# A change to a kernel

A Trainium2 kernel in Tile for eight cores. Each change is traced through the code before it is run; then its result is given, and at the end why.

## The inputs

From the reference program:

~~~python
D_MODEL = 1024
BATCH = 1
SEQ = 256
DEPTH = 2
HEAD_DIM = 64
MIX_WIDTH = D_MODEL
MOBA_HEADS = 6
MLSTM_HEADS = 4
SWA_Q_HEADS = 6
SWA_KV_HEADS = 2
MOBA_WIDTH = MOBA_HEADS * HEAD_DIM
MLSTM_WIDTH = MLSTM_HEADS * HEAD_DIM
SWA_Q_WIDTH = SWA_Q_HEADS * HEAD_DIM
SWA_KV_WIDTH = SWA_KV_HEADS * HEAD_DIM
MOBA_BLOCK = 256
MOBA_TOPK = 3
MOBA_Q_CHUNK = 64
MLSTM_CHUNK = 64
CONV_WIDTH = 4
SWA_WINDOW = 128
ROPE_THETA = 10000.0
D_FF = 4 * D_MODEL
NORM_EPS = 1e-6
IN_SPLITS = (MOBA_WIDTH, MOBA_WIDTH, MOBA_WIDTH, SWA_Q_WIDTH, SWA_KV_WIDTH, SWA_KV_WIDTH, 2 * MLSTM_WIDTH, MLSTM_WIDTH, MLSTM_WIDTH, MLSTM_HEADS, MLSTM_HEADS)
IN_WIDTH = sum(IN_SPLITS)
kernel_name = 'hybrid_moba_mlstm_swa_block'
_drawn_inputs = setup_float32
def setup_float32(seed: int = 0) -> dict:
    key = jax.random.key(0)
    ks = jax.random.split(key, 17)
    f32 = jnp.float32
    def nrm(k, shape, scale):
        return jax.random.normal(k, shape, f32) * scale
    return {
        'x': nrm(ks[0], (BATCH, SEQ, D_MODEL), 1.0),
        'ln1': 1.0 + nrm(ks[1], (DEPTH, D_MODEL), 0.02),
        'w_in': nrm(ks[2], (DEPTH, D_MODEL, IN_WIDTH), D_MODEL ** -0.5),
        'conv_w': nrm(ks[3], (DEPTH, CONV_WIDTH, 2 * MLSTM_WIDTH), CONV_WIDTH ** -0.5),
        'conv_b': nrm(ks[4], (DEPTH, 2 * MLSTM_WIDTH), 0.02),
        'igate_b': nrm(ks[5], (DEPTH, MLSTM_HEADS), 0.1),
        'fgate_b': jnp.linspace(3.0, 6.0, MLSTM_HEADS, dtype=f32)[None] + nrm(ks[6], (DEPTH, MLSTM_HEADS), 0.1),
        'mlstm_norm': 1.0 + nrm(ks[7], (DEPTH, MLSTM_HEADS, HEAD_DIM), 0.02),
        'moba_q_norm': 1.0 + nrm(ks[8], (DEPTH, HEAD_DIM), 0.02),
        'moba_k_norm': 1.0 + nrm(ks[9], (DEPTH, HEAD_DIM), 0.02),
        'swa_q_norm': 1.0 + nrm(ks[10], (DEPTH, HEAD_DIM), 0.02),
        'swa_k_norm': 1.0 + nrm(ks[11], (DEPTH, HEAD_DIM), 0.02),
        'swa_sinks': nrm(ks[12], (DEPTH, SWA_Q_HEADS), 1.0),
        'w_out': nrm(ks[13], (DEPTH, MIX_WIDTH, D_MODEL), MIX_WIDTH ** -0.5),
        'ln2': 1.0 + nrm(ks[14], (DEPTH, D_MODEL), 0.02),
        'w_up': nrm(ks[15], (DEPTH, D_MODEL, D_FF), D_MODEL ** -0.5),
        'w_down': nrm(ks[16], (DEPTH, D_FF, D_MODEL), D_FF ** -0.5),
    }
def setup_float32(seed=0):
    import zlib
    import numpy as np
    out = dict(_drawn_inputs(seed))
    spreads = {}
    factors = {'conv_b': 4.236,
     'igate_b': 64.0,
     'mlstm_norm': 4.718,
     'moba_q_norm': 8.0,
     'moba_k_norm': 8.0,
     'swa_q_norm': 8.0,
     'swa_k_norm': 8.0,
     'swa_sinks': 57.353}
    for name, (base, spread) in spreads.items():
        noise = np.random.default_rng([zlib.crc32(name.encode()), seed]).standard_normal(out[name].shape)
        drawn = base * np.exp(spread * noise) if base else spread * noise
        out[name] = __import__('jax').numpy.asarray(drawn.astype(out[name].dtype))
    for name, factor in factors.items():
        out[name] = (out[name] * factor).astype(out[name].dtype)
    return out
def setup_inputs():
    return {k: jnp.asarray(v).astype(jnp.bfloat16) for k, v in setup_float32(0).items()}
~~~

## The kernel

This version passes the check below. Parts that the changes do not touch are left out, as marked.

~~~python
import numpy as np
import ml_dtypes
from concourse import mybir
import concourse.bass as bass
BF = mybir.dt.bfloat16
F16 = mybir.dt.float16
F32 = mybir.dt.float32
ACT = mybir.ActivationFunctionType
ALU = mybir.AluOpType
AX = mybir.AxisListType
G = [list(range(8))]
NEG = -1.0e30
EPS = 1e-6
def input_shard_spec():
    cores = ("core_a", "core_b", "hbm")
    return {
        "w_out": (None, None, cores),
        "w_up": (None, None, cores),
        "w_down": (None, cores, None),
    }
def _consts():
    p = np.arange(128)[:, None]
    f = np.arange(128)[None, :]
    causal = np.where(f <= p, 0.0, NEG)
    strict = np.where(f > p, 0.0, NEG)
    drop_t = np.where(p <= f, 0.0, -NEG)
    zeros = np.zeros((128, 128))
    bits = lambda a: a.astype(ml_dtypes.bfloat16).view(np.uint16)
    inv = (np.float32(10000.0) ** (-np.arange(0, 64, 2, dtype=np.float32) / np.float32(64))).astype(np.float32)
    ang = np.arange(256, dtype=np.float32)[:, None] * inv[None, :]
    cos, sin = np.cos(ang).T, np.sin(ang).T
    cs = np.concatenate([np.concatenate([cos] * 4), np.concatenate([-sin, sin, -sin, sin])], 1)
    rope = cs.astype(np.float16).view(np.uint16)
    other = np.zeros((128, 512), np.uint16)
    rows = []
    for c in range(8):
        if c < 3:
            m = np.concatenate([causal, zeros, causal], 1)
        elif c < 6:
            m = np.concatenate([causal, strict, causal], 1)
        else:
            m = np.concatenate([drop_t, zeros, drop_t], 1)
        rows.append(np.concatenate([rope if c < 6 else other, bits(m)], 1))
    return np.stack(rows).reshape(8 * 128, 896).view(ml_dtypes.bfloat16)
def kernel(tc, ins, outs):
    nc = tc.nc
    out = outs[0]
    V, S, P, T, SY = nc.vector, nc.scalar, nc.gpsimd, nc.tensor, nc.sync
    pid = nc.partition_id()
    only = "this arm runs only on the cores whose index gives a value in this range"
    aj = nc.s_assert_within(pid + 0, 0, 5, skip_runtime_bounds_check_because=only)
    bj = nc.s_assert_within(pid + 0, 0, 2, skip_runtime_bounds_check_because=only)
    sj = nc.s_assert_within(pid - 3, 0, 2, skip_runtime_bounds_check_because=only)
    mj = nc.s_assert_within(pid - 6, 0, 1, skip_runtime_bounds_check_because=only)
    d_cst = nc.inline_tensor(_consts(), name="ccst")
    ORD = tc.manual_schedule(engines={mybir.EngineType.SP, mybir.EngineType.PE})
    ORD.__enter__()
    def after(inst, target):
        tc.add_manual_dep(inst.ins, target.ins.name, mybir.DependencyInfo(mybir.DependencyClass.Sync, mybir.DependencyReason.DATA), reason="keep the DMA engines free for the exchange")
    with tc.sbuf_pool(name="cst", bufs=1) as cp, tc.sbuf_pool(name="act", bufs=1) as ap, tc.psum_pool(name="ps", bufs=7) as pp, tc.psum_pool(name="wps", bufs=1) as wp_:
        def ps(dt=F32):
            return pp.tile([128, 512 if dt == F32 else 1024], dt, tag="ps", name="ps")
        first = tc.manual_schedule(engines={mybir.EngineType.Activation, mybir.EngineType.DVE, mybir.EngineType.Pool})
        first.__enter__()
        xn = cp.tile([128, 2, 1024], BF, name="xn")
        lnr = cp.tile([32, 128], BF, name="lnr")
        S.dma_start(out=xn[:, 0, :], in_=ins["x"][0, 0:128, :])
# ... lines 68 to 70 left out
        S.dma_start(out=lnr[0:16, :], in_=ins["ln1"].rearrange("l (k p) -> (l k) p", p=128))
        S.dma_start(out=lnr[16:32, :], in_=ins["ln2"].rearrange("l (k p) -> (l k) p", p=128))
        wz = cp.tile([128, 512], BF, name="wz")
        V.memset(wz[:], 0.0)
        epsc = cp.tile([128, 1], F32, name="epsc")
        V.memset(epsc[:], EPS)
        vid = V.partition_id()
        early = cp.tile([128, 8], F32, name="early")
        V.memset(early[:, bass.ds(vid, 1)], 0.0)
        ident32 = cp.tile([128, 128], F32, name="ident32")
        P.memset(ident32[:], 0.0)
        P.affine_select(out=ident32[:], in_=ident32[:], compare_op=ALU.not_equal, fill=1.0, base=0, pattern=[[-1, 128]], channel_multiplier=1)
        ident = cp.tile([128, 128], BF, name="ident")
        P.tensor_copy(ident[:], ident32[:])
        ident16 = cp.tile([128, 128], F16, name="ident16")
        P.tensor_copy(ident16[:], ident32[:])
        snkb = cp.tile([128, 4, 6], BF, name="snkb")
        P.memset(snkb[:, :, 0:3], NEG)
        P.dma_start(out=snkb[:, :, 3:6], in_=ins["swa_sinks"].rearrange("l (h j) -> (l h) j", j=3).partition_broadcast(128))
        ones_bf = cp.tile([128, 128], BF, name="ones_bf")
        P.memset(ones_bf[:], 1.0)
        triu = cp.tile([128, 128], BF, name="triu")
        P.affine_select(out=triu[:], in_=ones_bf[:], compare_op=ALU.is_ge, fill=0.0, base=0, pattern=[[1, 128]], channel_multiplier=-1)
        zero32 = cp.tile([128, 256], F32, name="zero32")
        P.memset(zero32[:], 0.0)
        xc = cp.tile([128, 2, 259], BF, name="xc")
        P.memset(xc[:, :, 0:3], 0.0)
        v1 = cp.tile([128, 2, 2, 65], BF, name="v1")
        P.memset(v1[:, :, :, 64:65], 1.0)
        mean8 = cp.tile([8, 128], BF, name="mean8")
        P.memset(mean8[:], 1.0 / 1024)
        avg = cp.tile([128, 1], BF, name="avg")
        P.memset(avg[:], 1.0 / 128)
        lneps = cp.tile([128, 1], F32, name="lneps")
        P.memset(lneps[:], float(np.log(4 * EPS)))
        cbr = cp.tile([128, 2, 128], BF, name="cbr")
        P.memset(cbr[:], 0.0)
        wps = wp_.tile([128, 512], F32, tag="warm", name="warm")
        w_in = [cp.tile([128, 8, 520], BF, name=f"w_in{l}") for l in range(2)]
        w_out = [cp.tile([128, 8, 128], BF, name=f"w_out{l}") for l in range(2)]
        w_up = [cp.tile([128, 8, 512], BF, name=f"w_up{l}") for l in range(2)]
        w_dn = [cp.tile([128, 4, 1024], BF, name=f"w_dn{l}") for l in range(2)]
        gnr = cp.tile([2, 2, 64], BF, name="gnr")
        igb = cp.tile([128, 2, 2, 4], BF, name="igb")
        mln = cp.tile([128, 2, 4, 64], BF, name="mln")
        cwr = cp.tile([8, 2, 128], BF, name="cwr")
        cst = cp.tile([128, 896], BF, name="cst")
        cossin = cst[:, 0:512].bitcast(F16)
        amask = cst[:, 512:896]
        def load_cst(l):
            if l == 0:
                SY.dma_start(out=cst[:], in_=d_cst[bass.ds(pid * 128, 128), :])
        def load_attention(l, first=None):
            src = ins["w_in"][l].rearrange("(k p) n -> p k n", p=128)
            w = w_in[l]
            def ld(k0, k1, c0, c1, off):
                view = src[:, k0:k1, off:off + c1 - c0] if isinstance(off, int) else src[:, k0:k1, bass.ds(off, c1 - c0)]
                i = SY.dma_start(out=w[:, k0:k1, c0:c1], in_=view)
                if first is not None:
                    after(i, first)
            with tc.If(pid < 3) as c1:
                ld(0, 4, 128, 256, bj * 128 + 384)
                ld(4, 8, 128, 256, bj * 128 + 384)
                ld(0, 4, 0, 128, bj * 128)
                ld(4, 8, 0, 128, bj * 128)
                if l == 0:
                    SY.dma_start(out=gnr[:, 0, :], in_=ins["moba_q_norm"][:, :])
                    SY.dma_start(out=gnr[:, 1, :], in_=ins["moba_k_norm"][:, :])
                load_cst(l)
                ld(0, 8, 256, 384, bj * 128 + 768)
            with c1.Else():
                ld(0, 4, 128, 256, 1536)
                ld(4, 8, 128, 256, 1536)
                ld(0, 8, 0, 64, sj * 64 + 1152)
                ld(0, 8, 64, 128, sj * 64 + 1344)
                if l == 0:
                    SY.dma_start(out=gnr[:, 0, :], in_=ins["swa_q_norm"][:, :])
                    SY.dma_start(out=gnr[:, 1, :], in_=ins["swa_k_norm"][:, :])
                load_cst(l)
                ld(0, 8, 256, 384, 1664)
        def load_mlstm(l, first=None):
            src = ins["w_in"][l].rearrange("(k p) n -> p k n", p=128)
            w = w_in[l]
            def ld(k0, k1, c0, c1, off):
                view = src[:, k0:k1, off:off + c1 - c0] if isinstance(off, int) else src[:, k0:k1, bass.ds(off, c1 - c0)]
                i = SY.dma_start(out=w[:, k0:k1, c0:c1], in_=view)
                if first is not None:
                    after(i, first)
            ld(0, 8, 512, 518, mj * 2 + 2816)
            ld(0, 8, 0, 128, mj * 128 + 1792)
            ld(0, 8, 128, 256, mj * 128 + 2048)
            if l == 0:
                SY.dma_start(out=cwr[:], in_=ins["conv_w"].rearrange("l w (q j p) -> (l w) q j p", j=2, p=128)[:, :, bass.ds(mj, 1), :].rearrange("a q j p -> a q (j p)"))
                SY.dma_start(out=cbr[0:2], in_=ins["conv_b"].rearrange("l (q j p) -> l q j p", j=2, p=128)[:, :, bass.ds(mj, 1), :].rearrange("a q j p -> a q (j p)"))
                SY.dma_start(out=igb[:, :, 0, :], in_=ins["igate_b"][:, :].partition_broadcast(128))
                SY.dma_start(out=igb[:, :, 1, :], in_=ins["fgate_b"][:, :].partition_broadcast(128))
            ld(0, 8, 256, 384, mj * 128 + 2304)
            ld(0, 8, 384, 512, mj * 128 + 2560)
            load_cst(l)
            if l == 0:
                SY.dma_start(out=mln[:], in_=ins["mlstm_norm"][:, :, :].partition_broadcast(128))
        def load_w_out(l, first=None):
            src = ins["w_out"][l]
            ds = [
                SY.dma_start(out=w_out[l][:, 0:3, :], in_=src[0:384, :].rearrange("(k p) n -> p k n", p=128)),
                SY.dma_start(out=w_out[l][:, 6:8, :], in_=src[384:640, :].rearrange("(k p) n -> p k n", p=128)),
                SY.dma_start(out=w_out[l][0:64, 3:6, :], in_=src[640:832, :].rearrange("(k p) n -> p k n", p=64)),
                SY.dma_start(out=w_out[l][64:128, 3:6, :], in_=src[832:1024, :].rearrange("(k p) n -> p k n", p=64)),
            ]
            if first is not None:
                for d in ds:
                    after(d, first)
        def load_ffn(l, first=None):
            for k in range(0, 8, 2):
                d = SY.dma_start(out=w_up[l][:, k:k + 2, :], in_=ins["w_up"][l, 128 * k:128 * (k + 2), :].rearrange("(k p) n -> p k n", p=128))
                if first is not None:
                    after(d, first)
            for k in range(4):
                d = SY.dma_start(out=w_dn[l][:, k, :], in_=ins["w_down"][l, 128 * k:128 * (k + 1), :])
                if first is not None:
                    after(d, first)
        def warm(n):
            for _ in range(n):
                T.matmul(wps[:], lhsT=wz[:, 0:128], rhs=wz[:], start=True, stop=True)
        warm(13)
        xsq = ap.tile([128, 1024], BF, name="xsq")
        ms = ap.tile([128, 2], F32, name="ms0")
        dgr = cp.tile([128, 2, 128], F16, name="dgr")
        xsq1 = ap.tile([128, 1024], BF, name="xsq1")
        msp = ap.tile([128, 2, 2], F32, name="msp")
# ... lines 201 to 210 left out
        prm = cp.tile([128, 4, 8], F32, name="prm")
        V.tensor_copy(prm[:], pt[:, 0:32].rearrange("p (a k) -> p a k", a=4))
        gown = cp.tile([128, 4], F32, name="gown")
        V.tensor_copy(gown[:], prm[:, :, bass.ds(vid, 1)].rearrange("p a k -> p (a k)"))
        xT = cp.tile([128, 8, 256], F16, name="xT0")
        for k in range(8):
# ... lines 217 to 219 left out
            if k % 2:
                S.activation(xT[:, k, :], pt[:, 0:256], ACT.Copy, scale=prm[:, 0, k:k + 1])
            else:
                V.tensor_scalar(xT[:, k, :], pt[:, 0:256], prm[:, 0, k:k + 1], None, op0=ALU.mult)
        xo_ = ap.tile([128, 2, 128], BF, name="xo_")
        V.tensor_copy(xo_[:], xn[:, :, bass.ds(vid * 128, 128)])
        first.__exit__(None, None, None)
        big = {(n, h): cp.tile([128, 8, 128], BF, name=f"{n}{h}") for n in ("yall0_", "x1T0_", "pa0_", "xT1_", "yall1_", "x1T1_", "pa1_", "og_") for h in range(2)}
        small = {n: cp.tile([8, 256], BF, name="st" + n) for n in ("x1T0_", "xT1_", "x1T1_")}
        group = tc.collective(replica_groups=G, shared_outs=[t[:] for t in big.values()] + [t[:] for t in small.values()], sems=len(big) + len(small))
        cc = group.__enter__()
        sems = list(cc.sems)
        def gather(src, name, h):
            dst, r = big[name, h], sems.pop()
            inc = cc.remote_dma_broadcast_einops(dst[:], src, remote_sem=r, repeat="R p f -> S p R f")
            return dst, r, inc
        def swap(src, name, h):
            dst, r = big[name, h], sems.pop()
            inc = cc.remote_dma_broadcast_einops(dst[:], src, remote_sem=r, rearrange="R p S f -> S p R f")
            return dst, r, inc
        def arrive(sent):
            dst, r, inc = sent
            cc.wait_inc(r, inc, acquire=[dst[:]])
            return dst
        def send_squares(src, name):
            sq = ap.tile([128, 256], BF, name="sqo")
            mine = ap.tile([1, 256], BF, name="strow")
            for h in range(2):
                st = ps()
                c = slice(128 * h, 128 * h + 128)
                S.activation(sq[:, c], src[:, c], ACT.Square)
                T.matmul(st[0:1, c], lhsT=ones_bf[:, 0:1], rhs=sq[:, c], start=True, stop=True)
                S.copy(mine[:, c], st[0:1, c])
            r = sems.pop()
            inc = cc.remote_dma_broadcast_einops(small[name][:], mine[:], remote_sem=r, repeat="R p f -> S (R p) f")
            return small[name], r, inc
        def power(dst, src, e, **kw):
            S.activation(dst, src, ACT.Ln, **kw)
            S.activation(dst, dst, ACT.Exp, scale=e)
        tab = cp.tile([128, 2, 2, 2, 256], F16, name="tab")
        am = cp.tile([128, 2, 2, 386], BF, name="am")
        gT_ = cp.tile([128, 2, 2, 2], F32, name="gT_")
        perm = cp.tile([128, 128], F16, name="perm")
        bones = cp.tile([128, 128], BF, name="bones")
        def attention_constants():
# ... lines 265 to 270 left out
            gd = ap.tile([2, 2, 2, 128], BF, name="gd")
# ... lines 272 to 276 left out
        def attention_gains(gd):
            pt = ps(BF)
            for q in range(2):
                for i in range(2):
                    T.transpose(pt[:, 4 * q + 2 * i:4 * q + 2 * i + 2], gd[:, q, i, :], ident[0:2, 0:2])
            V.tensor_copy(gT_[:, 1], pt[:, 4:8].rearrange("p (i l) -> p i l", i=2))
            V.tensor_scalar(gT_[:, 0], pt[:, 0:4].rearrange("p (i l) -> p i l", i=2), 0.125, None, op0=ALU.mult)
        def attention_masks():
            P.tensor_copy(am[:, :, :, 0:128].rearrange("p l h s -> p (l h) s"), amask[:, 0:128].unsqueeze(1).to_broadcast([128, 4, 128]))
            P.tensor_copy(am[:, :, :, 129:385].rearrange("p l h s -> p (l h) s"), amask[:, 128:384].unsqueeze(1).to_broadcast([128, 4, 256]))
            for c in (128, 385):
                P.tensor_copy(am[:, :, :, c].rearrange("p l h -> p (l h)"), snkb[:, :, bass.ds(aj, 1)].rearrange("p a j -> p (a j)"))
        def tables(l, q):
            for i in range(2):
                (P if l else V).tensor_scalar(tab[:, l, q, i, :], cossin[:, 256 * i:256 * i + 256], gT_[:, q, i, l:l + 1], None, op0=ALU.mult)
        def replicated_sums(rows):
            rep = ps()
            T.matmul(rep[:, 0:256], lhsT=mean8[:], rhs=rows[:], start=True, stop=True)
            return rep
        def rstd_of(src, shape, name, e=-0.5):
            r = ap.tile(shape, F32, name=name)
            power(r[:], src, e, bias=epsc[:])
            return r
        def natural_sums(rows):
            t = ps()
            for m in range(2):
                T.matmul(t[:, m:m + 1], lhsT=rows[:, 128 * m:128 * m + 128], rhs=mean8[:, 0:1], start=True, stop=True)
            return t[:, 0:2]
        def half_of(xT, k, m):
            return xT[m][:, k, :] if isinstance(xT, list) else xT[:, k, 128 * m:128 * (m + 1)]
        def attention(l, xT, rows, yT, begun):
            W = w_in[l]
# ... lines 309 to 314 left out
            def values(m):
                for k in range(8):
                    T.matmul(pv[:, 128 * m:128 * m + 128], lhsT=half_of(xT, k, m), rhs=W[:, k, 256:384], start=(k == 0), stop=(k == 7))
# ... lines 318 to 331 left out
            qh = ap.tile([128, 2, 256], F16, name="qh")
            qs = ap.tile([128, 2, 256], BF, name="qs")
            ta = ap.tile([128, 2, 256], F16, name="ta")
            tb = ap.tile([128, 2, 256], F16, name="tb")
            ri = ap.tile([128, 2, 256], F16, name="ri")
            rl_ = ap.tile([128, 2, 256], F32, name="rl_")
            qT = ap.tile([128, 2, 256], F16, name="qT")
            rots, ssts = [None, None], [None, None]
            def sums(q):
                if rows is None:
                    S.copy(qh[:, q, :], pq[q][:, 0:256])
                else:
                    V.tensor_tensor(qh[:, q, :], pq[q][:, 0:256], rr[:], op=ALU.mult)
                V.tensor_tensor(qs[:, q, :], qh[:, q, :], qh[:, q, :], op=ALU.mult)
                rots[q] = ps()
                T.matmul(rots[q][:, 0:256], lhsT=perm[:], rhs=qh[:, q, :], start=True, stop=True)
                ssts[q] = ps()
                T.matmul(ssts[q][:, 0:256], lhsT=bones[:], rhs=qs[:, q, :], start=True, stop=True)
            def rinv(q):
                S.activation(rl_[:, q, :], ssts[q][:, 0:256], ACT.Ln, scale=1.0 / 64, bias=epsc[:])
                S.activation(ri[:, q, :], rl_[:, q, :], ACT.Exp, scale=-0.5)
            def rotate(q):
                V.tensor_tensor(ta[:, q, :], qh[:, q, :], tab[:, l, q, 0, :], op=ALU.mult)
                V.tensor_tensor(tb[:, q, :], rots[q][:, 0:256], tab[:, l, q, 1, :], op=ALU.mult)
                V.tensor_tensor(ta[:, q, :], ta[:, q, :], tb[:, q, :], op=ALU.add)
            def norm(q):
                V.tensor_tensor(qT[:, q, :], ta[:, q, :], ri[:, q, :], op=ALU.mult)
# ... lines 359 to 391 left out
            v = ap.tile([128, 2, 128], BF, name="v")
# ... lines 393 to 399 left out
            mx = ap.tile([128, 2, 2], F32, name="mx")
            den = ap.tile([128, 2, 2], F32, name="den")
# ... lines 402 to 410 left out
            for m in range(2):
                n = 128 * (m + 1)
                c = slice(129 * m, 129 * m + n + 1)
                p_ = ap.tile([128, 2, n + 1], BF, name=f"pr{m}")
# ... lines 415 to 418 left out
            for m in range(2):
                d_ = ap.tile([128, 2, 128], BF, name=f"dg{m}")
# ... lines 421 to 424 left out
            for m in range(2):
# ... lines 426 to 430 left out
                p_ = ap.tile([128, 2, n], BF, name=f"pT{m}")
# ... lines 432 to 446 left out
        dcv = cp.tile([128, 2, 8, 128], BF, name="dcv")
        cvc = cp.tile([128, 16], F32, name="cvc")
        def conv_diagonals(l, qs=(0, 1)):
            for q in qs:
                for w in range(4):
                    (P if l else V).tensor_scalar(dcv[:, l, 4 * q + w, :], ident[:], cvc[:, 8 * q + 4 * l + w:8 * q + 4 * l + w + 1], None, op0=ALU.mult)
        def mlstm(l, xT, rows, yT, begun):
            W = w_in[l]
# ... lines 455 to 457 left out
            so = ap.tile([128, 2, 128], F32, name="so")
            vo = [None, None]
            def values(m, k0=0, k1=8):
                if k0 == 0:
                    vo[m] = ps()
                for k in range(k0, k1):
                    T.matmul(vo[m][:, 0:256], lhsT=half_of(xT, k, m), rhs=W[:, k, 256:512], start=(k == 0), stop=(k == 7))
            def gates(m):
                S.activation(v1[:, m, :, 0:64], vo[m][:, 0:128].rearrange("p (h d) -> p h d", h=2), ACT.Copy, scale=one[m])
                S.activation(so[:, m, :], vo[m][:, 128:256], ACT.Tanh, scale=half[m])
            pg = ps()
            def gate_sums(m):
                for k in range(8):
                    T.matmul(pg[:, 6 * m:6 * m + 6], lhsT=half_of(xT, k, m), rhs=W[:, k, 512:518], start=(k == 0), stop=(k == 7))
            pz = []
            def project(q, k0, k1, ms=(0, 1)):
                for k in range(k0, k1):
                    for m in ms:
                        T.matmul(pz[q][:, 128 * m:128 * m + 128], lhsT=W[:, k, 128 * q:128 * q + 128], rhs=half_of(xT, k, m), start=(k == 0), stop=(k == 7))
            def conv_in(q):
                if rows is None:
                    V.tensor_copy(xc[:, q, 3:259], pz[q][:, 0:256])
                else:
                    V.tensor_tensor(xc[:, q, 3:259], pz[q][:, 0:256], rr[:], op=ALU.mult)
# ... lines 482 to 493 left out
            gt = ap.tile([128, 2, 2, 2], F32, name="gt")
# ... lines 495 to 498 left out
            fa = ap.tile([128, 2, 2], F32, name="fa")
            lf = ap.tile([128, 2, 2], F32, name="lf")
# ... lines 501 to 507 left out
            if rows is not None:
                rr = ap.tile([128, 256], F32, name="rrm")
# ... lines 510 to 514 left out
            if rows is not None:
                hs = ap.tile([128, 2], F32, name="hs")
# ... lines 517 to 521 left out
            lf2 = ap.tile([128, 2, 2, 2], BF, name="lf2")
# ... lines 523 to 542 left out
            bn = ap.tile([128, 2, 2], F32, name="bn")
            an = ap.tile([128, 2, 2], F32, name="an")
# ... lines 545 to 551 left out
            qk = ap.tile([128, 2, 256], BF, name="qk")
            th = ap.tile([128, 2, 256], F32, name="th")
            zs = []
            def conv(q):
                z = ps()
                for w in range(4):
                    T.matmul(z[:, 0:256], lhsT=dcv[:, l, 4 * q + w, :], rhs=xc[:, q, w:w + 256], start=(w == 0), stop=False)
                T.matmul(z[:, 0:256], lhsT=cbr[:, q, :], rhs=ident[:, l:l + 1].to_broadcast([128, 256]), start=False, stop=True)
                S.activation(th[:, q, :], z[:, 0:256], ACT.Tanh, scale=0.5)
                zs.append(z)
            mr = []
            mh = ap.tile([128, 2, 2, 256], BF, name="mh")
            def running_max(h):
                ar = ps()
                for m in range(2):
                    T.matmul(ar[:, 128 * m:128 * m + 128], lhsT=an[:, m, h:h + 1].to_broadcast([128, 128]), rhs=ident32[:], start=True, stop=True)
                m_ = ap.tile([128, 256], F32, name=f"mr{h}")
                V.tensor_tensor_scan(m_[:], ar[:, 0:256], zero32[:], 0.0, op0=ALU.max, op1=ALU.max)
                mr.append(m_)
                P.tensor_copy(mh[:, h, 0], m_[:])
                P.tensor_tensor(mh[:, h, 1], m_[:], mh[:, h, 0], op=ALU.subtract)
            wt = [ap.tile([128, 384], F32, name=f"wt{h}") for h in range(2)]
            def weights(h):
                for b in range(2):
                    V.scalar_tensor_tensor(wt[h][:, 128 * b:128 * b + 128], mr[h][:, 128 * b:128 * b + 128], an[:, b, h:h + 1], amask[:, 0:128], op0=ALU.subtract, op1=ALU.max)
                S.activation(wt[h][:, 0:256], wt[h][:, 0:256], ACT.Exp, scale=-1.0)
                S.activation(wt[h][:, 256:384], mr[h][:, 128:256], ACT.Exp, bias=an[:, 0, h:h + 1], scale=-1.0)
            def silu(q):
                V.scalar_tensor_tensor(qk[:, q, :], th[:, q, :], 1.0, zs[q][:, 0:256], op0=ALU.add, op1=ALU.mult)
# ... lines 581 to 593 left out
            fl = ap.tile([128, 2, 2], F32, name="fl")
            def floor_m():
                mp = ps()
                for h in range(2):
                    for m in range(2):
                        for i in range(2):
                            T.matmul(mp[:, 2 * h + m:2 * h + m + 1], lhsT=mh[:, h, i, 128 * m:128 * (m + 1)], rhs=avg[:], start=(i == 0), stop=(i == 1))
                return mp
# ... lines 602 to 622 left out
            yn = ap.tile([128, 2, 2, 64], BF, name="yn")
            u = ap.tile([128, 2, 2, 64], F32, name="u")
            u2 = ap.tile([128, 2, 2, 64], F32, name="u2")
            ug = ap.tile([128, 2, 2, 64], F32, name="ug")
            ssm = ap.tile([128, 2, 2], F32, name="ssm")
            dn = ap.tile([128, 2, 2], F32, name="dn")
            den = ap.tile([128, 2, 2], F32, name="mden")
            gTs = []
            for h in range(2):
                gT = ap.tile([128, 384], BF, name=f"gT{h}")
# ... lines 633 to 635 left out
            def squares(h):
                for m in range(2):
                    V.scalar_tensor_tensor(u2[:, h, m], u[:, h, m], 1.0, u[:, h, m], op0=ALU.mult, op1=ALU.mult, accum_out=ssm[:, h, m:m + 1])
# ... lines 639 to 674 left out
        for l in range(2):
            yT = [ap.tile([128, 128], BF, name=f"yT{l}{m}") for m in range(2)]
# ... lines 677 to 687 left out
            if l == 0:
                pt = ps(BF)
                for m in range(2):
                    T.transpose(pt[:, 128 * m:128 * m + 128], xo_[:, m, :], ident[:])
                xown = cp.tile([128, 256], F32, name="xown0")
                V.tensor_copy(xown[:], pt[:, 0:256])
            halves = [slice(0, 128), slice(128, 256)]
            sent = [gather(yT[h][:], f"yall{l}_", h) for h in range(2)]
            warm(3 if l else 1)
            g2 = gown[:, 2 + l:3 + l]
            xg = ap.tile([128, 256], F32, name="xg")
            P.tensor_scalar(xg[:], xown[:], g2, None, op0=ALU.mult)
            x1b = [ap.tile([128, 128], BF, name=f"x1b{h}") for h in range(2)]
            x1 = ap.tile([128, 256], F32, name="x1")
            xps, sent1 = [], []
            for h in range(2):
                yall = arrive(sent[h])
                xp = ps()
                for k in range(8):
                    T.matmul(xp[:, 0:128], lhsT=w_out[l][:, k, :], rhs=yall[:, k, :], start=(k == 0), stop=(k == 7))
                V.scalar_tensor_tensor(x1b[h][:], xp[:, 0:128], g2, xg[:, halves[h]], op0=ALU.mult, op1=ALU.add)
                sent1.append(gather(x1b[h][:], f"x1T{l}_", h))
                xps.append(xp)
            for h in range(2):
                i = V.tensor_tensor(x1[:, halves[h]], xps[h][:, 0:128], xown[:, halves[h]], op=ALU.add)
            if l == 0:
                with tc.If(pid < 6) as larm:
                    load_attention(1, i)
                with larm.Else():
                    load_mlstm(1, i)
            warm(3)
            sent2 = send_squares(x1, f"x1T{l}_")
            hT = [ap.tile([128, 4, 128], BF, name=f"hT{h}") for h in range(2)]
            rl = [ap.tile([128, 4, 128], BF, name=f"rl{h}") for h in range(2)]
            for h in range(2):
                x1T = arrive(sent1[h])
                for f in range(0, 4, 2):
                    if h == 1 and f == 2:
                        srow = arrive(sent2)
                        if l == 0:
                            rep = replicated_sums(srow)
                            r2 = rstd_of(rep[:, 0:256], [128, 256], "r2", -1.0)
                            ms2 = ap.tile([128, 256], F32, name="ms2")
                            V.tensor_scalar(ms2[:], rep[:, 0:256], EPS, None, op0=ALU.add)
                            xm = ap.tile([128, 256], F32, name="xm")
                            V.tensor_tensor(xm[:], x1[:], ms2[:], op=ALU.mult)
                            r2g = ap.tile([128, 256], F32, name="r2g")
                            S.activation(r2g[:], r2[:], ACT.Copy, scale=gown[:, 1:2])
                        else:
                            rs2 = ap.tile([128, 2], F32, name="rs2")
# ... lines 738 to 740 left out
                            for g in range(2):
                                T.transpose(xt[:, 128 * g:128 * g + 128], x1[:, 128 * g:128 * g + 128], ident32[:])
                            xnat = ap.tile([128, 2, 128], F32, name="xnat")
                            S.copy(xnat[:], xt[:, 0:256].rearrange("p (m d) -> p m d", m=2))
                    t = ps()
                    for g in range(2):
                        for k in range(8):
                            T.matmul(t[:, 128 * g:128 * g + 128], lhsT=w_up[l][:, k, 128 * (f + g):128 * (f + g) + 128], rhs=x1T[:, k, :], start=(k == 0), stop=(k == 7))
                    S.activation(rl[h][:, f:f + 2, :], t[:, 0:256].rearrange("p (g d) -> p g d", g=2), ACT.Relu)
                    V.tensor_tensor(hT[h][:, f:f + 2, :], rl[h][:, f:f + 2, :], rl[h][:, f:f + 2, :], op=ALU.mult)
            pd = [ap.tile([128, 8, 128], BF, name=f"pd{h}") for h in range(2)]
            sent = []
            if l == 0:
                sums = []
                for h in range(2):
                    for j, n in ((0, 2), (2, 2), (4, 2), (6, 1), (7, 1)):
                        t = ps()
                        for g in range(n):
                            for f in range(4):
                                T.matmul(t[:, 128 * g:128 * g + 128], lhsT=w_dn[l][:, f, 128 * (j + g):128 * (j + g) + 128], rhs=hT[h][:, f, :], start=(f == 0), stop=(f == 3))
                        (V.tensor_copy if j in (2, 6) else S.copy)(pd[h][:, j:j + n, :], t[:, 0:128 * n].rearrange("p (j d) -> p j d", j=n))
                    sent.append(swap(pd[h][:], f"pa{l}_", h))
                    if h == 0:
                        for g in range(2):
                            t = ps()
                            T.matmul(t[:, 0:128], lhsT=ident32[:], rhs=xm[:, halves[g]], start=True, stop=False)
                            sums.append(t)
                xb = [ap.tile([128, 128], BF, name=f"xb{h}") for h in range(2)]
                sent1 = []
                for h in range(2):
                    pa = arrive(sent[h])
                    for k in range(8):
                        T.matmul(sums[h][:, 0:128], lhsT=ident[:], rhs=pa[:, k, :], start=False, stop=(k == 7))
                    V.tensor_tensor(xb[h][:], sums[h][:, 0:128], r2g[:, halves[h]], op=ALU.mult)
                    sent1.append(gather(xb[h][:], "xT1_", h))
                    if h == 0:
                        warm(3)
                xown = cp.tile([128, 256], F32, name="xown1")
                for h in range(2):
                    V.tensor_tensor(xown[:, halves[h]], sums[h][:, 0:128], r2[:, halves[h]], op=ALU.mult)
                warm(1)
                xT = [arrive(sent1[0])]
                begun = [ps(), ps()]
                def begin(q, k0, k1):
                    for k in range(k0, k1):
                        T.matmul(begun[q][:, 0:128], lhsT=w_in[1][:, k, 128 * q:128 * q + 128], rhs=xT[0][:, k, :], start=(k == 0), stop=(k == 7))
# ... lines 787 to 789 left out
                begin(0, 4, 8)
                xT.append(arrive(sent1[1]))
                rows = arrive(sent2)
                tick = ap.tile([1, 1], BF, name="tick")
                i = V.tensor_copy(tick[:], xT[1][0:1, 0, 0:1])
                load_w_out(1, i)
                load_ffn(1, i)
            else:
                for m in range(2):
                    for n in range(4):
                        t = ps()
                        for f in range(4):
                            T.matmul(t[:, 0:256], lhsT=hT[m][:, f, :], rhs=w_dn[l][:, f, 256 * n:256 * n + 256], start=(f == 0), stop=(f == 3))
                        (S.copy if n % 2 else V.tensor_copy)(pd[m][:, 2 * n:2 * n + 2, :], t[:, 0:256].rearrange("p (j d) -> p j d", j=2))
                    sent.append(swap(pd[m][:], f"pa{l}_", m))
                yo = [ap.tile([128, 128], BF, name=f"yo{m}") for m in range(2)]
                sent1 = []
                for m in range(2):
                    pa = arrive(sent[m])
                    t = ps()
                    for k in range(8):
                        T.matmul(t[:, 0:128], lhsT=ident[:], rhs=pa[:, k, :], start=(k == 0), stop=(k == 7))
                    V.scalar_tensor_tensor(yo[m][:], t[:, 0:128], rs2[:, m:m + 1], xnat[:, m, :], op0=ALU.mult, op1=ALU.add)
                    sent1.append(gather(yo[m][:], "og_", m))
                    if m == 0:
                        warm(4)
                og = [arrive(sent1[m]) for m in range(2)]
                group.__exit__(None, None, None)
                SY.dma_start(out=out[0, 0:128, :], in_=og[0][:].rearrange("p r f -> p (r f)"))
                S.dma_start(out=out[0, 128:256, :], in_=og[1][:].rearrange("p r f -> p (r f)"))
    ORD.__exit__(None, None, None)
~~~

## The check

Each version is built for the chip and then run in the instruction-level simulator with its race detector on. The run must end, and the outputs must be finite and agree with the reference within bounds. A version can fail by a data race, a semaphore race, a deadlock, NaN or inf, wrong values, a read of memory that it has not written, or a refusal by the build. The simulator fills memory that was never written with NaN and refuses most reads of bytes that still belong to an earlier tile. Tile gives a tile its slot at its first write; tiles of one tag take their slots in the order in which the code first writes them, while other ready work may be reordered; a deadlock over slots is found when the kernel is built. The race detector takes semaphore waits and drains, with what follows from them, as order. Queue order serves between TensorE's matmuls and transposes, except in the row-tile case below; on another engine it does not order a compute instruction's write after an earlier compute instruction's read, whatever the distance. It also counts as data races, when nothing orders them, two engines on one PSUM bank and 32-partition quadrant, reads included; two matmuls from different row tiles of one tiling mode into one bank and quadrant; and two Pool instructions in which different Q7 cores both read or both write the same 16 partitions, the cores being counted from each operand's start partition. A wait on an engine's compute instruction covers its earlier compute instructions. Most reads of SBUF or PSUM bytes last written under another tensor's name are refused, padding included.

## Change 1, to the kernel above

~~~diff
--- before.py
+++ after.py
@@ -16,7 +16,7 @@
     return {
         "w_out": (None, None, cores),
         "w_up": (None, None, cores),
-        "w_down": (None, cores, None),
+        "w_down": (None, None, cores),
     }
 def _consts():
     p = np.arange(128)[:, None]
@@ -109,7 +109,7 @@
         w_in = [cp.tile([128, 8, 520], BF, name=f"w_in{l}") for l in range(2)]
         w_out = [cp.tile([128, 8, 128], BF, name=f"w_out{l}") for l in range(2)]
         w_up = [cp.tile([128, 8, 512], BF, name=f"w_up{l}") for l in range(2)]
-        w_dn = [cp.tile([128, 4, 1024], BF, name=f"w_dn{l}") for l in range(2)]
+        w_dn = [cp.tile([128, 8, 4, 128], BF, name=f"w_dn{l}") for l in range(2)]
         gnr = cp.tile([2, 2, 64], BF, name="gnr")
         igb = cp.tile([128, 2, 2, 4], BF, name="igb")
         mln = cp.tile([128, 2, 4, 64], BF, name="mln")
@@ -120,7 +120,7 @@
         def load_cst(l):
             if l == 0:
                 SY.dma_start(out=cst[:], in_=d_cst[bass.ds(pid * 128, 128), :])
-        def load_attention(l, first=None):
+        def load_attention(l, first=None, part=None):
             src = ins["w_in"][l].rearrange("(k p) n -> p k n", p=128)
             w = w_in[l]
             def ld(k0, k1, c0, c1, off):
@@ -128,6 +128,12 @@
                 i = SY.dma_start(out=w[:, k0:k1, c0:c1], in_=view)
                 if first is not None:
                     after(i, first)
+            if part == 1:
+                with tc.If(pid < 3) as c1:
+                    ld(0, 8, 256, 384, bj * 128 + 768)
+                with c1.Else():
+                    ld(0, 8, 256, 384, 1664)
+                return
             with tc.If(pid < 3) as c1:
                 ld(0, 4, 128, 256, bj * 128 + 384)
                 ld(4, 8, 128, 256, bj * 128 + 384)
@@ -137,7 +143,8 @@
                     SY.dma_start(out=gnr[:, 0, :], in_=ins["moba_q_norm"][:, :])
                     SY.dma_start(out=gnr[:, 1, :], in_=ins["moba_k_norm"][:, :])
                 load_cst(l)
-                ld(0, 8, 256, 384, bj * 128 + 768)
+                if part is None:
+                    ld(0, 8, 256, 384, bj * 128 + 768)
             with c1.Else():
                 ld(0, 4, 128, 256, 1536)
                 ld(4, 8, 128, 256, 1536)
@@ -147,8 +154,9 @@
                     SY.dma_start(out=gnr[:, 0, :], in_=ins["swa_q_norm"][:, :])
                     SY.dma_start(out=gnr[:, 1, :], in_=ins["swa_k_norm"][:, :])
                 load_cst(l)
-                ld(0, 8, 256, 384, 1664)
-        def load_mlstm(l, first=None):
+                if part is None:
+                    ld(0, 8, 256, 384, 1664)
+        def load_mlstm(l, first=None, part=None):
             src = ins["w_in"][l].rearrange("(k p) n -> p k n", p=128)
             w = w_in[l]
             def ld(k0, k1, c0, c1, off):
@@ -156,16 +164,19 @@
                 i = SY.dma_start(out=w[:, k0:k1, c0:c1], in_=view)
                 if first is not None:
                     after(i, first)
-            ld(0, 8, 512, 518, mj * 2 + 2816)
-            ld(0, 8, 0, 128, mj * 128 + 1792)
-            ld(0, 8, 128, 256, mj * 128 + 2048)
+            if part in (None, 0):
+                ld(0, 8, 512, 518, mj * 2 + 2816)
+                ld(0, 8, 0, 128, mj * 128 + 1792)
+            if part in (None, 1):
+                ld(0, 8, 128, 256, mj * 128 + 2048)
             if l == 0:
                 SY.dma_start(out=cwr[:], in_=ins["conv_w"].rearrange("l w (q j p) -> (l w) q j p", j=2, p=128)[:, :, bass.ds(mj, 1), :].rearrange("a q j p -> a q (j p)"))
                 SY.dma_start(out=cbr[0:2], in_=ins["conv_b"].rearrange("l (q j p) -> l q j p", j=2, p=128)[:, :, bass.ds(mj, 1), :].rearrange("a q j p -> a q (j p)"))
                 SY.dma_start(out=igb[:, :, 0, :], in_=ins["igate_b"][:, :].partition_broadcast(128))
                 SY.dma_start(out=igb[:, :, 1, :], in_=ins["fgate_b"][:, :].partition_broadcast(128))
-            ld(0, 8, 256, 384, mj * 128 + 2304)
-            ld(0, 8, 384, 512, mj * 128 + 2560)
+            if part in (None, 2):
+                ld(0, 8, 256, 384, mj * 128 + 2304)
+                ld(0, 8, 384, 512, mj * 128 + 2560)
             load_cst(l)
             if l == 0:
                 SY.dma_start(out=mln[:], in_=ins["mlstm_norm"][:, :, :].partition_broadcast(128))
@@ -185,8 +196,8 @@
                 d = SY.dma_start(out=w_up[l][:, k:k + 2, :], in_=ins["w_up"][l, 128 * k:128 * (k + 2), :].rearrange("(k p) n -> p k n", p=128))
                 if first is not None:
                     after(d, first)
-            for k in range(4):
-                d = SY.dma_start(out=w_dn[l][:, k, :], in_=ins["w_down"][l, 128 * k:128 * (k + 1), :])
+            for c in range(0, 8, 2):
+                d = SY.dma_start(out=w_dn[l][:, c:c + 2].rearrange("p c f n -> p c (f n)"), in_=ins["w_down"][l, 512 * c:512 * (c + 2), :].rearrange("(c p f) n -> p c (f n)", c=2, f=4))
                 if first is not None:
                     after(d, first)
         def warm(n):
@@ -224,7 +235,9 @@
         xo_ = ap.tile([128, 2, 128], BF, name="xo_")
         V.tensor_copy(xo_[:], xn[:, :, bass.ds(vid * 128, 128)])
         first.__exit__(None, None, None)
-        big = {(n, h): cp.tile([128, 8, 128], BF, name=f"{n}{h}") for n in ("yall0_", "x1T0_", "pa0_", "xT1_", "yall1_", "x1T1_", "pa1_", "og_") for h in range(2)}
+        big = {(n, h): cp.tile([128, 8, 128], BF, name=f"{n}{h}") for n in ("yall0_", "x1T0_", "xT1_", "yall1_", "x1T1_", "og_") for h in range(2)}
+        pieces = ((0, 0, 1), (0, 1, 2), (0, 2, 4), (1, 0, 2), (1, 2, 3), (1, 3, 4))
+        big.update({(f"h{l}_{f0}_", h): cp.tile([128, 8, 128 * (f1 - f0)], BF, name=f"h{l}_{f0}_{h}") for l in range(2) for h, f0, f1 in pieces})
         small = {n: cp.tile([8, 256], BF, name="st" + n) for n in ("x1T0_", "xT1_", "x1T1_")}
         group = tc.collective(replica_groups=G, shared_outs=[t[:] for t in big.values()] + [t[:] for t in small.values()], sems=len(big) + len(small))
         cc = group.__enter__()
@@ -232,10 +245,6 @@
         def gather(src, name, h):
             dst, r = big[name, h], sems.pop()
             inc = cc.remote_dma_broadcast_einops(dst[:], src, remote_sem=r, repeat="R p f -> S p R f")
-            return dst, r, inc
-        def swap(src, name, h):
-            dst, r = big[name, h], sems.pop()
-            inc = cc.remote_dma_broadcast_einops(dst[:], src, remote_sem=r, rearrange="R p S f -> S p R f")
             return dst, r, inc
         def arrive(sent):
             dst, r, inc = sent
@@ -685,7 +694,10 @@
             if l == 0:
                 load_w_out(0)
                 load_ffn(0)
-            if l == 0:
+                with tc.If(pid < 6) as larm:
+                    load_attention(1, None, 0)
+                with larm.Else():
+                    load_mlstm(1, None, 0)
                 pt = ps(BF)
                 for m in range(2):
                     T.transpose(pt[:, 128 * m:128 * m + 128], xo_[:, m, :], ident[:])
@@ -693,7 +705,14 @@
                 V.tensor_copy(xown[:], pt[:, 0:256])
             halves = [slice(0, 128), slice(128, 256)]
             sent = [gather(yT[h][:], f"yall{l}_", h) for h in range(2)]
-            warm(3 if l else 1)
+            if l == 0:
+                tick0 = ap.tile([1, 1], BF, name="tick0")
+                i = P.memset(tick0[:], 0.0)
+                with tc.If(pid < 6) as larm:
+                    load_attention(1, i, 1)
+                with larm.Else():
+                    load_mlstm(1, i, 1)
+            warm(1)
             g2 = gown[:, 2 + l:3 + l]
             xg = ap.tile([128, 256], F32, name="xg")
             P.tensor_scalar(xg[:], xown[:], g2, None, op0=ALU.mult)
@@ -709,19 +728,16 @@
                 sent1.append(gather(x1b[h][:], f"x1T{l}_", h))
                 xps.append(xp)
             for h in range(2):
-                i = V.tensor_tensor(x1[:, halves[h]], xps[h][:, 0:128], xown[:, halves[h]], op=ALU.add)
-            if l == 0:
-                with tc.If(pid < 6) as larm:
-                    load_attention(1, i)
-                with larm.Else():
-                    load_mlstm(1, i)
+                V.tensor_tensor(x1[:, halves[h]], xps[h][:, 0:128], xown[:, halves[h]], op=ALU.add)
             warm(3)
             sent2 = send_squares(x1, f"x1T{l}_")
-            hT = [ap.tile([128, 4, 128], BF, name=f"hT{h}") for h in range(2)]
-            rl = [ap.tile([128, 4, 128], BF, name=f"rl{h}") for h in range(2)]
-            for h in range(2):
-                x1T = arrive(sent1[h])
-                for f in range(0, 4, 2):
+            wu = w_up[l][:].rearrange("p k (q f) -> p k f q", f=4)
+            sent = []
+            for h, f0, f1 in pieces:
+                hT = ap.tile([128, 128 * (f1 - f0)], BF, name=f"hT{h}{f0}")
+                if f0 == 0:
+                    x1T = arrive(sent1[h])
+                for f in range(f0, f1):
                     if h == 1 and f == 2:
                         srow = arrive(sent2)
                         if l == 0:
@@ -743,38 +759,30 @@
                             xnat = ap.tile([128, 2, 128], F32, name="xnat")
                             S.copy(xnat[:], xt[:, 0:256].rearrange("p (m d) -> p m d", m=2))
                     t = ps()
-                    for g in range(2):
-                        for k in range(8):
-                            T.matmul(t[:, 128 * g:128 * g + 128], lhsT=w_up[l][:, k, 128 * (f + g):128 * (f + g) + 128], rhs=x1T[:, k, :], start=(k == 0), stop=(k == 7))
-                    S.activation(rl[h][:, f:f + 2, :], t[:, 0:256].rearrange("p (g d) -> p g d", g=2), ACT.Relu)
-                    V.tensor_tensor(hT[h][:, f:f + 2, :], rl[h][:, f:f + 2, :], rl[h][:, f:f + 2, :], op=ALU.mult)
-            pd = [ap.tile([128, 8, 128], BF, name=f"pd{h}") for h in range(2)]
-            sent = []
+                    for k in range(8):
+                        T.matmul(t[:, 0:128], lhsT=wu[:, k, f, :], rhs=x1T[:, k, :], start=(k == 0), stop=(k == 7))
+                    V.scalar_tensor_tensor(hT[:, 128 * (f - f0):128 * (f - f0) + 128], t[:, 0:128], 0.0, t[:, 0:128], op0=ALU.max, op1=ALU.mult)
+                sent.append(gather(hT[:], f"h{l}_{f0}_", h))
+            def arrive_hidden(h):
+                for (hh, f0, f1), g in zip(pieces, sent):
+                    if hh == h:
+                        a = arrive(g)
+                        for f in range(f0, f1):
+                            for c in range(8):
+                                yield (c, f), a[:, c, 128 * (f - f0):128 * (f - f0) + 128]
             if l == 0:
                 sums = []
                 for h in range(2):
-                    for j, n in ((0, 2), (2, 2), (4, 2), (6, 1), (7, 1)):
-                        t = ps()
-                        for g in range(n):
-                            for f in range(4):
-                                T.matmul(t[:, 128 * g:128 * g + 128], lhsT=w_dn[l][:, f, 128 * (j + g):128 * (j + g) + 128], rhs=hT[h][:, f, :], start=(f == 0), stop=(f == 3))
-                        (V.tensor_copy if j in (2, 6) else S.copy)(pd[h][:, j:j + n, :], t[:, 0:128 * n].rearrange("p (j d) -> p j d", j=n))
-                    sent.append(swap(pd[h][:], f"pa{l}_", h))
-                    if h == 0:
-                        for g in range(2):
-                            t = ps()
-                            T.matmul(t[:, 0:128], lhsT=ident32[:], rhs=xm[:, halves[g]], start=True, stop=False)
-                            sums.append(t)
+                    t = ps()
+                    T.matmul(t[:, 0:128], lhsT=ident32[:], rhs=xm[:, halves[h]], start=True, stop=False)
+                    sums.append(t)
                 xb = [ap.tile([128, 128], BF, name=f"xb{h}") for h in range(2)]
                 sent1 = []
                 for h in range(2):
-                    pa = arrive(sent[h])
-                    for k in range(8):
-                        T.matmul(sums[h][:, 0:128], lhsT=ident[:], rhs=pa[:, k, :], start=False, stop=(k == 7))
+                    for n, ((c, f), a) in enumerate(arrive_hidden(h)):
+                        T.matmul(sums[h][:, 0:128], lhsT=w_dn[l][:, c, f, :], rhs=a, start=False, stop=(n == 31))
                     V.tensor_tensor(xb[h][:], sums[h][:, 0:128], r2g[:, halves[h]], op=ALU.mult)
                     sent1.append(gather(xb[h][:], "xT1_", h))
-                    if h == 0:
-                        warm(3)
                 xown = cp.tile([128, 256], F32, name="xown1")
                 for h in range(2):
                     V.tensor_tensor(xown[:, halves[h]], sums[h][:, 0:128], r2[:, halves[h]], op=ALU.mult)
@@ -792,27 +800,21 @@
                 rows = arrive(sent2)
                 tick = ap.tile([1, 1], BF, name="tick")
                 i = V.tensor_copy(tick[:], xT[1][0:1, 0, 0:1])
+                with tc.If(pid < 6) as larm:
+                    pass
+                with larm.Else():
+                    load_mlstm(1, i, 2)
                 load_w_out(1, i)
                 load_ffn(1, i)
             else:
-                for m in range(2):
-                    for n in range(4):
-                        t = ps()
-                        for f in range(4):
-                            T.matmul(t[:, 0:256], lhsT=hT[m][:, f, :], rhs=w_dn[l][:, f, 256 * n:256 * n + 256], start=(f == 0), stop=(f == 3))
-                        (S.copy if n % 2 else V.tensor_copy)(pd[m][:, 2 * n:2 * n + 2, :], t[:, 0:256].rearrange("p (j d) -> p j d", j=2))
-                    sent.append(swap(pd[m][:], f"pa{l}_", m))
                 yo = [ap.tile([128, 128], BF, name=f"yo{m}") for m in range(2)]
                 sent1 = []
                 for m in range(2):
-                    pa = arrive(sent[m])
                     t = ps()
-                    for k in range(8):
-                        T.matmul(t[:, 0:128], lhsT=ident[:], rhs=pa[:, k, :], start=(k == 0), stop=(k == 7))
+                    for n, ((c, f), a) in enumerate(arrive_hidden(m)):
+                        T.matmul(t[:, 0:128], lhsT=a, rhs=w_dn[l][:, c, f, :], start=(n == 0), stop=(n == 31))
                     V.scalar_tensor_tensor(yo[m][:], t[:, 0:128], rs2[:, m:m + 1], xnat[:, m, :], op0=ALU.mult, op1=ALU.add)
                     sent1.append(gather(yo[m][:], "og_", m))
-                    if m == 0:
-                        warm(4)
                 og = [arrive(sent1[m]) for m in range(2)]
                 group.__exit__(None, None, None)
                 SY.dma_start(out=out[0, 0:128, :], in_=og[0][:].rearrange("p r f -> p (r f)"))
~~~

### Trace

1. Hunks, in order.
 - `w_down` is sharded by columns, so a core holds [2, 4096, 128].
 - `w_dn` becomes [128, 8, 4, 128], still 8192 bytes per partition.
 - `load_attention` and `load_mlstm` gain `part`. `load_ffn` fills `w_dn` in four DMAs of 1024 rows.
 - `big` loses `pa0_` and `pa1_` and gains twelve `h…` tiles. `swap` goes.
 - Layer-1 `w_in` loads are split over three places, one tied to a Pool memset of `tick0`. `warm` counts change.
 - The hidden loop runs over `pieces` with new `hT` tiles. `rl` and `pd` go, and the square becomes one VectorE instruction.
 - Down projections read gathered hidden tiles through `arrive_hidden`.

2. Do the `w_dn` rows match the hidden units? The source is `"(c p f) n -> p c (f n)"` with c=2, f=4, so p=128. For c=0, partition 0 gets rows 0 to 3. For global c=7, partition 127, f=3, the row is 512·7+4·127+3 = 4095. On the up side, `rearrange("p k (q f) -> p k f q", f=4)` makes `wu[:, k, f, q]` local column 4q+f, which is global unit 512·core+4q+f. The gather puts core c at `a[:, c, …]`. Both sides name unit 512c+4q+f. The stationary operand steps 4 bf16 elements along the free dimension and keeps one partition dimension, so its layout is consistent.

3. Do gather shapes and semaphores agree? The widths of `pieces` are 1, 1, 2, 2, 1, 1 blocks, and each destination is [128, 8, 128·width]. `big` holds 12+12 = 24 entries and `small` 3, so `sems` is 27. Pops: six pairs of ordinary gathers (12), six hidden gathers in each of two layers (12), and one pop per `small` entry (3). The call using `xT1_` lies in the partly omitted part, but its tile and name are unchanged. Each semaphore belongs to one transfer, so no later increment can satisfy an earlier wait.

4. Does each consumer wait for its piece? `arrive_hidden(0)` walks pieces 0, 1, 2 and yields 8, 8 and 16 pairs: f=0, f=1, then f=2,3. `arrive_hidden(1)` yields 16, 8, 8. Both give 32, so `n == 31` is the true last. Every piece is gathered before the first such wait in program order, on every core, so no cross-core cycle forms. `wait_inc(..., acquire=[dst[:]])` precedes the matmuls that read the tile.

5. The layer-0 accumulator: `sums[h]` begins with `ident32` times `xm`, start=True, and 32 matmuls follow with start=False. The two halves occupy different live PSUM tiles, hence different banks, so neither start clears the other's bits. `xm` is written at h=1, f=2 (piece four, counting from zero), before these matmuls. The result is [own output column, token], which agrees with `r2g`. In layer 1 the operands are exchanged, giving [token, own column], which agrees with `rs2[:, m:m + 1]` and `xnat[:, m, :]`.

6. PSUM slots: hidden `t` tiles are transient, one read each. The two `sums` and later two `begun` tiles make four long-lived ones out of seven slots. `sums` are freed by the `xown1` reads, which need nothing from `begun`. No slot cycle appears.

7. Are all layer-1 input weights loaded? Attention part 0 covers columns 0:256 and part 1 covers 256:384. mLSTM part 0 covers 512:518 and 0:128, part 1 covers 128:256, part 2 covers 256:512. `begin` reads 0:256, written by the two earlier calls in either arm. Part 2 is issued before layer 1's `values`, with Tile ordering the tile accesses. Its dependence on `tick` comes after the `xT[1]` arrival, which does not need columns 256:512. The empty arm `pass` moves no data. `tick0` depends on no DMA, so the added dependency closes no loop.

8. SBUF growth: `big` grows from 32 KiB to 24+32 = 56 KiB per partition. `rl` returns 2 KiB and `pd` 4 KiB; `hT` stays at 2 KiB. Net growth is about 18 KiB. The full total cannot be formed, because tiles are left out, but the printed ones come nowhere near the limit.

9. Reuse of `hT`: six names, `hT00`, `hT01`, `hT02`, `hT10`, `hT12`, `hT13`, each rewritten in layer 1. Tile orders that write after the layer-0 broadcast read. The `h0_…` and `h1_…` destinations are distinct, so a fast peer cannot overwrite a tile still being read.

10. The new square: `V.scalar_tensor_tensor(hT[...], t[:, 0:128], 0.0, t[:, 0:128], op0=ALU.max, op1=ALU.mult)`. Algebraically max(t,0)·t is the squared ReLU. Is the operand placement legal? `t = ps()` is PSUM, and both tensor inputs are that tile; the scalar is an immediate. The Trainium skill's page "PSUM — Partial Sum Buffer" states that a VectorE instruction may take at most one tensor input from PSUM, and that with two the second reads as zeros without an error. The listed exceptions, pointer scalars and the MATCH_VALUE_LOAD pairs, do not cover this one. The removed code put ReLU into SBUF `rl` and multiplied two SBUF operands.

11. Consequence by that rule: the second input is 0, so every `hT` element is max(t,0)·0 = 0, in all six pieces of both layers. All gathered tiles hold finite zeros, and the 32 matmuls add nothing. Layer 0 leaves only the `xm` residual, and layer 1 only `xnat`. The feed-forward contribution vanishes from the output: finite but wrong.

12. Weighing: layout, semaphores, accumulation, weight loading and slots hold. One fault stands, the two PSUM tensor inputs of the new square, present on every schedule. The stated effect is silent zeros, so wrong values are forecast. A refusal by the build is the nearest alternative, and a simulator that reads both operands would let the version pass.

Verdict before the run: it gives wrong values (chance of passing: 36 in 100).

### Result

The version was refused by the build.

~~~text
AssertionError: scalar_tensor_tensor: in0 and in1 cannot both be in PSUM; an instruction reads at most one non-scalar input from PSUM (copy one to SBUF first)
~~~

## Trying a fix

Step 10 found this fault: in0 and in1 of the refused scalar_tensor_tensor are both `t[:, 0:128]` from `ps()`. The build refuses what step 11 expected to give zeros. One operand pair must come from SBUF. Other printed VectorE lines have at most one PSUM tensor input.

~~~diff
--- before.py
+++ after.py
@@ -762,5 +762,7 @@
                     for k in range(8):
                         T.matmul(t[:, 0:128], lhsT=wu[:, k, f, :], rhs=x1T[:, k, :], start=(k == 0), stop=(k == 7))
-                    V.scalar_tensor_tensor(hT[:, 128 * (f - f0):128 * (f - f0) + 128], t[:, 0:128], 0.0, t[:, 0:128], op0=ALU.max, op1=ALU.mult)
+                    rl = ap.tile([128, 128], BF, name=f"rl{h}{f}")
+                    S.activation(rl[:], t[:, 0:128], ACT.Relu)
+                    V.tensor_tensor(hT[:, 128 * (f - f0):128 * (f - f0) + 128], rl[:], rl[:], op=ALU.mult)
                 sent.append(gather(hT[:], f"h{l}_{f0}_", h))
             def arrive_hidden(h):
~~~

ScalarE alone reads `t`, and VectorE squares the SBUF tile `rl`, so the refused operand pair is gone and the rounding is that of the original kernel. Eight `rl` tiles take 2 KiB per partition, as before. The refusal may have hidden a fault in the 27 semaphores, the empty `If` arm or the split loads. The traced layout and waits hold, so a pass is more likely. Chance of passing: 77 in 100.

The patched version passed the check.

The run confirms that the refusal is gone and that no second fault shows in the check; the patched version was not run on a chip. The patch cures the fault and gives up only the one-instruction square. "One operand pair must come from SBUF" asks too much: one PSUM input is allowed, so a ReLU in `rl`, passed as in1 beside `t[:, 0:128]`, would be another repair.

## Why change 1 failed

The deciding rule is the limit of one non-scalar input from PSUM per instruction, which the build asserts and the Trainium skill's PSUM page gives for VectorE. The assertion falls in the build, before any simulation. Before the change, `S.activation` took each block out of PSUM into `rl[h]`, so the multiply read SBUF alone.

On a chip. The build refuses this version, so no program exists and nothing reaches a chip.

The trace in hindsight. Step 10 found the illegal pair and the right rule. Step 11 went wrong: "every `hT` element is max(t,0)·0 = 0". It took the page's account of an executed instruction for the outcome of this check, without asking what the builder does with an operand that breaks a stated limit. The check names a refusal by the build among its outcomes, and the build comes before any value is computed. Step 12 put the refusal only second and even allowed for a pass.

The printed code held a hint: the removed lines moved `t` through `rl` in SBUF first, and `silu` and `rotate` pair a PSUM input with an SBUF one.

The recount confirms the 27 semaphores, the 32 pairs per half, row 4095 and the growth of 18 KiB. Step 8's "nowhere near the limit" was not added up and is false: the printed tiles of the failing version come to about 189 KiB per partition, and the eight `rl` tiles of the patched version add 2 KiB, where the Trainium skill's SBUF page leaves about 208 KiB usable. They still fit, as the pass shows. The layout, arrivals and loads that steps 2 to 7 closed stand in the patched version.

To carry over. Wherever a VectorE instruction takes two tensor inputs, as when a fused one replaces a ScalarE evacuation followed by a multiply, check that at most one of them is in PSUM, the same tile passed twice counting as two. Where both are, expect the build to refuse it before any value is computed.
